# A change to a kernel

A Trainium2 kernel in raw Bass. Each change is traced through the code before it is run; then its result is given, and at the end why.

## The inputs

From the reference program:

~~~python
D_MODEL = 1024
BATCH = 1
SEQ = 256
DEPTH = 2
DEC_BATCH = 8
DEC_SEQ = 4
PAST_LEN = 2048
PAGE_SIZE = 128
GLA_HEADS = 4
GLA_DK = D_MODEL // 2
GLA_DV = D_MODEL
GLA_HDK = GLA_DK // GLA_HEADS
GLA_HDV = GLA_DV // GLA_HEADS
GLA_GATE_RANK = 16
GLA_TAU = 16.0
GLA_CHUNK = 64
GLA_SPLITS = [GLA_DK, 2 * GLA_DK, 2 * GLA_DK + GLA_DV, 2 * GLA_DK + 2 * GLA_DV]
GLA_IN = 2 * GLA_DK + 2 * GLA_DV + GLA_GATE_RANK
D_RNN = 1280
RG_BLOCKS = 8
RG_BLOCK = D_RNN // RG_BLOCKS
CONV_W = 4
RG_C = 8.0
PEER_HEADS = 8
PEER_NKEYS = 128
PEER_N = PEER_NKEYS * PEER_NKEYS
PEER_DQ = 256
PEER_DHALF = PEER_DQ // 2
PEER_TOPK = 16
PEER_TOKEN_BLOCK = 256
EPS = 1e-6
N_GLA = (DEPTH + 1) // 2
N_RG = DEPTH // 2
kernel_name = 'hybrid_gla_rglru_peer_step'
~~~

The reference program's inputs, by name, type and shape:

~~~text
x_prompt: float32 [1, 256, 1024]
x_sample: float32 [8, 4, 1024]
c_prompt: float32 [1, 1024]
c_sample: float32 [8, 1024]
state_gla: float32 [1, 8, 4, 128, 256]
state_rglru_h: float32 [1, 8, 1280]
state_rglru_conv: float32 [1, 8, 3, 1280]
ada_w: float32 [2, 1024, 6144]
ada_b: float32 [2, 6144]
norm_mix_g: float32 [2, 1024]
norm_ffn_g: float32 [2, 1024]
gla_w_in: float32 [1, 1024, 3088]
gla_w_gate2: float32 [1, 16, 512]
gla_b_gate: float32 [1, 512]
gla_onorm_g: float32 [1, 256]
gla_w_out: float32 [1, 1024, 1024]
rg_w_in: float32 [1, 1024, 2560]
rg_conv_w: float32 [1, 4, 1280]
rg_conv_b: float32 [1, 1280]
rg_w_a: float32 [1, 8, 160, 160]
rg_b_a: float32 [1, 1280]
rg_w_x: float32 [1, 8, 160, 160]
rg_b_x: float32 [1, 1280]
rg_lambda: float32 [1, 1280]
rg_w_out: float32 [1, 1280, 1024]
peer_w_q: float32 [2, 1024, 2048]
peer_sub_keys: float32 [2, 8, 2, 128, 128]
peer_u: float32 [2, 16384, 1024]
peer_v: float32 [2, 16384, 1024]
final_norm_g: float32 [1024]
~~~

## The kernel

This version passes the check below. Parts that the changes do not touch are left out, as marked.

~~~python
from contextlib import ExitStack
import concourse.bass as bass
from concourse import mybir
F32 = mybir.dt.float32
F32R = mybir.dt.float32r
U32 = mybir.dt.uint32
BF16 = mybir.dt.bfloat16
ALU = mybir.AluOpType
ACT = mybir.ActivationFunctionType
AX_X = mybir.AxisListType.X
P = 128
D = 1024
KD = D // P
SEQ = 256
NB, NT = 8, 4
T = SEQ + NB * NT
NSEQ = 1 + NB
EPS = 1e-6
HEADS, HDV = 4, 256
CH = 64
NCH = SEQ // CH
# ... lines 22 to 24 left out
RT = DR // P
PH, TOPK, NKEY = 8, 16, 128
SLOTS = PH * TOPK
GROUPS = SEQ // 2
LATE = GROUPS // 2
EARLY = NKEY - LATE
POOL_LOWS = 56
PICKS = PH // 4 * TOPK
GRING = 3
GUSES = [len(range(b, 2 * PICKS, GRING)) for b in range(GRING)]
def spread(first, step):
    at = {}
# ... lines 37 to 43 left out
RING = 4
# ... lines 45 to 67 left out
for _c in range(NKEY):
    U0_ITEMS.append(("u", _c))
    for _g, _b in enumerate(ADA_BODIES):
        if _c - _b in ADA_AT:
            U0_ITEMS.append(("ada", (ADA_FIRST + _g) * KD + ADA_AT.index(_c - _b)))
U0_AT = {item: at for at, item in enumerate(U0_ITEMS)}
MIX_ADA = {j: [] for j in range(24)}
for _a in range(24):
    MIX_ADA[_a // 4 * 3 + max(0, _a % 4 - 1)].append(16 + _a)
MIX_ITEMS = []
# ... lines 78 to 86 stand in the diff
MIX_MODS = {10: 2, 16: 3, 20: 4}
U_LOADS = (len(U0_ITEMS), NKEY)
STREAM, SPLIT, LOWS, BANKED, RAW = {}, {}, {}, {}, {}
_n = _m = _l = _u = _r = 0
for _name, _c, _kind in SEGMENTS:
    STREAM[_name], SPLIT[_name], LOWS[_name], BANKED[_name], RAW[_name] = _n, _m, _l, _u, _r
    _n += {"ada_a": 0, "gla_in": len(MIX_ITEMS), "rg_in": len(RG_ITEMS), "uv0": len(U0_ITEMS) + NKEY}.get(_name, _c)
    _m += _c if _kind == "split" else 0
    _l += (_c - POOL_LOWS if _name[:2] == "uv" else _c) if _kind == "split" else 0
    _u += 0 if _name[:3] == "ada" else {"uv0": EARLY, "uv1": EARLY, "gla_out": 0, "rg_out": 0}.get(_name, _c)
    _r += _c if _name[:3] == "ada" else 0
def u_load(lay, c):
    at = U0_AT["u", c] if lay == 0 else c
    return at % RING, (STREAM[f"uv{lay}"] // RING + at // RING + 1) * 16
def mix_load(kind, c):
    at = MIX_AT[kind, c]
    return at % RING, (STREAM["gla_in"] // RING + at // RING + 1) * 16
def rg_load(kind, c):
    at = RG_AT[kind, c]
    return at % RING, (STREAM["rg_in"] // RING + at // RING + 1) * 16
def ada_load(a):
    at = U0_AT["ada", a]
# ... lines 109 to 114 left out
def build_step(nc, xt, ct, par, con, ada, gla_in, w_lr, w_gate2, gla_out, wq, keys, u_tab, u_rows, v_tab, rg_in, gates,
               rg_out, rg_tail, gla_state, h_state, conv_state,
               y_out, gla_p_out, gla_s_out, h_out, conv_p_out, conv_s_out):
    with ExitStack() as ctx:
        def sb(name, shape, dt=F32):
            return ctx.enter_context(nc.sbuf_tensor(name, shape, dt))
        def sem(name):
            return ctx.enter_context(nc.semaphore(name))
        hid_hi = sb("hid_hi", [P, KD, T], F32R)
        hid_lo = sb("hid_lo", [P, KD, T], F32R)
        raw = sb("raw", [P, RING, D])
        w_hi = sb("w_hi", [P, 2, D], F32R)
        w_lo = sb("w_lo", [P, 2, D], F32R)
        oh_lo = sb("oh_lo", [P, 2, 2, NKEY], F32R)
        oh_eq = sb("oh_eq", [P, 2, 2, NKEY], BF16)
        sel_w = sb("sel_w", [P, 2, T], F32R)
        sel_i = sb("sel_i", [P, 2, T])
        mod = sb("mod", [P, 2, 6, KD, NSEQ])
        parm = sb("parm", [P, PAR_N])
        const = sb("const", [P, 2 * P])
# ... lines 135 to 141 stand in the diff
            n = 1
            for d in dims:
                n *= d
# ... lines 145 to 158 left out
        hid = area(32256, KD, T)
        mean, root, newt = area(31392, T), area(31680, T), area(31968, T)
# ... lines 161 to 190 left out
        yb = area(2880, RT, T)
# ... lines 192 to 195 left out
        mult = xb
# ... lines 197 to 200 left out
        sp = area(21056, 9, RT)
# ... lines 202 to 233 left out
        def pcol(name, a=0, b=None):
            lo, hi = PAR_COLS[name]
            return parm[:, lo + a:hi if b is None else lo + b]
# ... lines 237 to 240 left out
        pu = ctx.enter_context(nc.psum_tensor("pu", [P, 4, 512], F32))
        pm = ctx.enter_context(nc.psum_tensor("pm", [P, 4, 512], F32))
        raw_full = [sem(f"raw_full{s}") for s in range(RING)]
        first_in = [sem(f"first_in{n}") for n in range(KD)]
# ... lines 245 to 250 stand in the diff
        split_used = sem("split_used")
        raw_used = sem("raw_used")
        gate_used = sem("gate_used")
        pu_evac = sem("pu_evac")
# ... lines 255 to 260 left out
        smp_low = sem("smp_low")
# ... lines 262 to 280 left out
        swa_ready = sem("swa_ready")
        scaled_ready = sem("scaled_ready")
        mix_added = sem("mix_added")
        vec = sem("vec")
        act_own = sem("act_own")
        (consts_in, ones_set, cond_ready, side_in, sq_ready, sum_ready, mean_ready, root_ready, hid_ready, hh_ready,
         hl_ready) = [sem(n) for n in (
            "consts_in", "ones_set", "cond_ready", "side_in", "sq_ready", "sum_ready", "mean_ready", "root_ready",
            "hid_ready", "hh_ready", "hl_ready")]
        (lr_ready, lrt_ready, z_ready, absz_ready, minz_ready, log_ready, cum_ready, exps_ready, dend_ready,
         edend_ready, ke_ready, q_ready, qk_ready, tr_ready, tr_evac, sc_ready, sc_masked, qm_zero, qm_ready,
         kem_ready, os_ready, os_evac, o_ready, o_evac, ds_ready, s_new, st_in, st_used, stn_ready, st_out,
         omean_ready, oroot_ready, oinv_ready, osc_ready, otr_ready, og_ready, og_low, gla_p_done) = [sem(n) for n in (
# ... lines 294 to 298 left out
        (rg_side, conv_vec, conv_own, conv_ready, tanh_ready, exp_a_ready, sqrt_ready, sp_ready, gelu_y, lame_ready, hs_ready,
         gate_evac, gx_ready, h_ready, hg_pool, hg_ready) = [
            sem(n) for n in ("rg_side", "conv_vec", "conv_own", "conv_ready", "tanh_ready", "exp_a_ready", "sqrt_ready",
                             "sp_ready", "gelu_y", "lame_ready", "hs_ready", "gate_evac", "gx_ready", "h_ready", "hg_pool",
# ... lines 303 to 310 left out
        HIGH_BEFORE = {"gla_in": 0, "gla_out": KD + 1, "wq0": 2 * KD + 2, "rg_in": 3 * KD + 3, "rg_out": 4 * KD + 4,
# ... lines 312 to 319 left out
        NORM_OF = {0: "gla_in", 1: "wq0", 2: "rg_in", 3: "wq1"}
# ... lines 321 to 325 left out
        def freed(eng, name, c, first_half=False):
            if first_half:
                eng.wait_ge(lo_pool, c + (int(name[2]) * POOL_LOWS + 1))
            else:
                eng.wait_ge(lo_done, c + (LOWS[name] + 1 - (POOL_LOWS if name[:2] == "uv" else 0)))
# ... lines 331 to 350 left out
        def _(sp_):
# ... lines 352 to 354 left out
            for n, name in enumerate(order):
# ... lines 356 to 381 left out
                elif name[:2] == "uv":
# ... lines 383 to 393 left out
                    else:
                        with sp_.Fori(1, (POOL_LOWS + RING) // RING) as i:
                            for s in range(RING):
                                freed(sp_, name, i * RING - RING + s, first_half=True)
                                sp_.dma_start(raw[:, s, :], u_tab[lay, i * RING + s]).then_inc(raw_full[s], 16)
                        with sp_.Fori((POOL_LOWS + RING) // RING, NKEY // RING) as i:
                            for s in range(RING):
                                freed(sp_, name, i * RING - RING + s)
                                sp_.dma_start(raw[:, s, :], u_tab[lay, i * RING + s]).then_inc(raw_full[s], 16)
                    def v_load(first, last):
                        with sp_.Fori(first, last) as i:
                            for s in range(RING):
                                freed(sp_, name, i * RING + (NKEY - RING + s))
                                sp_.dma_start(raw[:, s, :], v_tab[lay, i * RING + s]).then_inc(raw_full[s], 16)
# ... lines 408 to 412 left out
                elif total > RING:
                    with sp_.Fori(1, total // RING) as i:
                        for s in range(RING):
                            freed(sp_, name, i * RING - RING + s)
                            sp_.dma_start(raw[:, s, :], srcs[name][i * RING + s]).then_inc(raw_full[s], 16)
            for two in range(KD // 2):
                sp_.wait_ge(out_ready, 2 * two + 2)
                sp_.dma_start(y_out[:, 2 * two:2 * two + 2, :], hid[:, 2 * two:2 * two + 2, :]).then_inc(y_done, 16)
            sp_.wait_ge(y_done, 16 * KD // 2)
        @block.gpsimd
        def _(pool):
            def norm_samples(n, lay, j_shift):
                h_s = hid[:, :, SEQ:T].rearrange("p k (b t) -> p k b t", b=NB)
                x_s = x[:, :, SEQ:T].rearrange("p k (b t) -> p k b t", b=NB)
                root_s = root[:, SEQ:T].rearrange("p (b t) -> p b t", b=NB).unsqueeze(1).to_broadcast([P, KD, NB, NT])
# ... lines 428 to 430 left out
                pool.wait_ge(sum_ready, n + 1)
# ... lines 432 to 434 left out
                pool.tensor_tensor(h_s, h_s, root_s, ALU.mult).then_inc(smp_own, 1)
                pool.wait_ge(smp_own, 2 * n + 2)
# ... lines 437 to 445 stand in the diff
                pool.wait_ge(smp_low, 2 + 2 * lay)
                pool.wait_ge(x_out, 16 * (lay + 1))
# ... lines 448 to 452 left out
                def early_low(i, s, slot):
                    pool.wait_ge(hi_done, i * RING + (m0 + s + 1))
                    pool.tensor_tensor(w_lo[:, s % 2, :], raw[:, slot, :], w_hi[:, s % 2, :].bitcast(F32),
                                       ALU.subtract).then_inc(lo_pool, 1)
# ... lines 457 to 463 left out
                def pick(n):
                    b, rows = n % GRING, n % PICKS
# ... lines 466 to 471 left out
                    pool.indirect_dma_start(picked[b], None, u_rows if n < PICKS else v_rows,
                                            bass.IndirectOffsetOnAxis(ap=pick_id[:, rows:rows + 1], axis=0)).then_inc(picked_in[b], 16)
# ... lines 474 to 480 left out
                pool.wait_ge(split_used, m0 + EARLY - 1)
# ... lines 482 to 490 left out
                firsts(0, True)
                with pool.Fori(1, GROUPS // 2) as i:
# ... lines 493 to 498 stand in the diff
                pool.dma_start(s_in[:, b, :], gla_state[b]).then_inc(st_in, 16)
            pool.wait_ge(exps_ready, 2)
# ... lines 501 to 523 left out
            pool.memset(ones, 1.0).then_inc(ones_set, 1)
# ... lines 525 to 534 left out
            pool.wait_ge(pu_evac, BANKED["rg_in"] + RT)
# ... lines 536 to 573 left out
        def _(act):
            own = [0]
            def link(ins):
                own[0] += 1
                ins.then_inc(act_own, 1)
                act.wait_ge(act_own, own[0])
# ... lines 580 to 588 left out
            def ada_half(g, half, acc):
# ... lines 590 to 593 left out
                act.activation(ada_row[:], acc[:, half * P:half * P + P], ACT.Copy).then_inc(ada_row_ready, 1)
            def ada_bias(g, turned):
                act.wait_ge(ada_tr, 2 * g + 2)
                for kk in range(KD):
                    at = kk % 2 * P + kk // 2 * 32
                    last = act.activation(mod[:, g // 6, g % 6, kk, :], turned[:, at:at + NSEQ], ACT.Identity,
                                          bias=pcol("ada_b", g * KD + kk, g * KD + kk + 1))
# ... lines 601 to 607 left out
            def high(s4, s2, full):
                act.wait_ge(raw_full[s4], full)
                act.activation(w_hi[:, s2, :], raw[:, s4, :], ACT.Copy).then_inc(hi_done, 1)
            def project(name, dest):
                total, m0, n0 = counts[name], SPLIT[name], STREAM[name]
                def group(i, first):
                    for s in range(2 if first else 0, 4):
                        act.wait_ge(split_used, i * 4 + (m0 + s - 1))
                        if not (first and s < 2):
                            act.activation(dest[:, i * 4 + (s - 2), :], pu[:, (s - 2) % 4, 0:T], ACT.Copy).then_inc(pu_evac, 1)
# ... lines 618 to 622 left out
                for s in range(2):
                    act.wait_ge(split_used, m0 + total - 1 + s)
                    act.activation(dest[:, total - 2 + s, :], pu[:, 2 + s, 0:T], ACT.Copy).then_inc(pu_evac, 1)
            def next_high(n, c):
                m, n0 = SPLIT[NORM_OF[n]], STREAM[NORM_OF[n]]
                if m + c >= 2:
                    act.wait_ge(split_used, m + c - 1)
                if n == 0:
                    slot, full = mix_load("w", c)
                    high(slot, c, full)
# ... lines 633 to 649 stand in the diff
                    act.activation(hid_hi[:, kk, 0:SEQ], hid[:, kk, 0:SEQ], ACT.Identity,
                                   bias=mod[:, lay, j_shift, kk, 0:1]).then_inc(hh_ready, 1)
            def out_ahead(name):
                for c in range(2):
                    act.wait_ge(split_used, SPLIT[name] + c - 1)
                    high(c, c, (STREAM[name] // RING + 1) * 16)
            def project_out(name, n):
                m0, n0 = SPLIT[name], STREAM[name]
                for c in range(2, KD):
                    act.wait_ge(split_used, m0 + c - 1)
# ... lines 660 to 666 left out
            def peer(lay):
# ... lines 668 to 673 left out
                for n in range(9):
                    act.wait_ge(s_ready, lay * 9 + n + 1)
                    act.activation(scor[n // 4][:, 4 * (n % 4):4 * (n % 4) + 4, :],
                                   pm[:, n % 4, :].rearrange("p (a n) -> p a n", a=4), ACT.Copy).then_inc(s_evac, 1)
# ... lines 678 to 682 left out
                m0, g0 = SPLIT[name], lay * GROUPS
                full0 = (STREAM[name] // RING + 1) * 16
                def gelu(tile, s):
                    act.activation(acts[:, bass.ds(tile, 1), :], pu[:, s % 4, 0:SEQ].unsqueeze(1),
                                   ACT.Gelu_apprx_tanh).then_inc(pu_evac, 1)
                def gelu_in_place(s):
                    act.activation(pu[:, s % 4, 0:SEQ], pu[:, s % 4, 0:SEQ], ACT.Gelu_apprx_tanh).then_inc(u_gelu, 1)
# ... lines 690 to 699 left out
                def u_early_ada(c):
                    act.wait_ge(split_used, m0 + c - 1)
                    slot, full = u_load(0, c)
# ... lines 703 to 706 left out
                def second_hot(i, s, first):
                    for r in range(2):
                        if not (first and s == 0):
                            act.wait_ge(oh_used, i * 8 + (g0 + 2 * s + r - 1))
                        for t in range(2):
                            last = act.activation(oh_b[:, r, t, :], iota, ACT.Abs, scale=-1.0,
                                                  bias=sel_i[:, 1, bass.ds(i * 16 + (4 * s + 2 * r + t), 1)])
                        last.then_inc(abs_done, 1)
                        act.wait_ge(abs_done, i * 8 + (g0 + 2 * s + r + 1))
                        act.activation(oh_b[:, r], oh_b[:, r].bitcast(F32), ACT.Relu, bias=1.0,
                                       scale=-1.0).then_inc(ob_act, 1)
# ... lines 718 to 729 left out
                def u_late_ada(n):
# ... lines 731 to 737 left out
                    slot, full = u_load(0, c)
# ... lines 739 to 762 left out
                def sample_step(c):
# ... lines 764 to 767 left out
                    if c == SGELU_AT:
                        act.wait_ge(dot_done, (lay + 1) * PICKS)
                        act.activation(pick_g, pick_u, ACT.Gelu_apprx_tanh).then_inc(sgelu_ready, 1)
                    for n in MIX_SCALE_AT.get(c, ()):
# ... lines 772 to 774 left out
                        act.activation(src if n else mix_acc, src, ACT.Identity,
                                       scale=pick_wa[:, n:n + 1]).then_inc(scaled_ready, 1)
# ... lines 777 to 791 left out
                    with act.Fori(1, LATE // 4) as i:
                        u_late(i, False)
# ... lines 794 to 800 stand in the diff
                for half in range(2):
                    act.wait_ge(v_bank, lay * 3 + 2 * half + 1)
                    act.activation(v_tok_out[:, 2 * half, :], pm[:, 2 * half, :], ACT.Copy).then_inc(v_evac_act, 1)
# ... lines 804 to 806 left out
            act.wait_ge(consts_in, 32)
            root_table()
            ada_half(0, 0, pu[:, ADA_BANK[0], :])
            norm_root(0)
            ada_half(0, 1, pu[:, ADA_BANK[0], :])
# ... lines 812 to 817 left out
            def evac(n):
                act.wait_ge(tr_ready, n + 1)
                kind, c, bank = TR[n]
                rows, width = 64, 256 if kind == "kes" else 512
                dst = {"v0": lambda: v_tok[:, c, 0:512], "v1": lambda: v_tok[:, c, 512:1024], "ke": lambda: ke_tok[:, c, :],
                       "vs": lambda: v_s, "kes": lambda: ke_s}[kind]()
                act.activation(dst, pm[0:rows, bank, 0:width], ACT.Copy).then_inc(tr_evac, 1)
            def o_copy(c):
                act.wait_ge(o_ready, c + 1)
                act.activation(o_sq[c], pm[:, O_BANK[c], :], ACT.Square)
                act.activation(o_tok[c], pm[:, O_BANK[c], :], ACT.Copy).then_inc(o_evac, 1)
            def gate_step(j):
                if j == 5:
                    act.wait_ge(lr_ready, 1)
                    act.activation(lr_t, pm[0:RANK, 0, 0:T], ACT.Copy).then_inc(lrt_ready, 1)
# ... lines 833 to 840 left out
                if j == 8:
                    act.activation(e_neg, e_neg, ACT.Ln, bias=1.0).then_inc(log_ready, 1)
# ... lines 843 to 853 left out
            for j in range(24):
                if j >= 2:
                    out_tile(j - 2)
                    ring_at, full = mix_load("w", j)
# ... lines 858 to 866 left out
                if j == 20:
# ... lines 868 to 871 left out
                    act.activation(o_s, pu[:, 3, 0:HDV], ACT.Copy).then_inc(os_evac, 1)
# ... lines 873 to 875 left out
                if j == 22:
# ... lines 877 to 879 left out
                    act.activation(o_root, o_mean, ACT.Abs_reciprocal_sqrt).then_inc(oroot_ready, 1)
                    act.wait_ge(oinv_ready, 1)
                    for n in range(2 * NCH + 1):
                        part = o_s if n == 2 * NCH else o_tok[n // 2][:, n % 2 * HDV:n % 2 * HDV + HDV]
                        act.activation(part, part, ACT.Identity, scale=o_root[:, n:n + 1]).then_inc(osc_ready, 1)
            m_out = SPLIT["gla_out"]
            out_tile(22)
            act.wait_ge(split_used, m_out - 1)
            high(0, 0, (STREAM["gla_out"] // RING + 1) * 16)
            out_tile(23)
            act.wait_ge(split_used, m_out)
            for kk in range(KD):
                if kk == 3:
                    act.wait_ge(og_ready, KD + 2)
                    act.activation(hid_hi[:, :, SEQ:T], gt[:, :, SEQ:T], ACT.Copy).then_inc(hh_ready, 1)
                act.wait_ge(og_ready, OG_AT[kk] + 1)
                act.activation(hid_hi[:, kk, 0:SEQ], gt[:, kk, 0:SEQ], ACT.Copy).then_inc(hh_ready, 1)
# ... lines 897 to 907 left out
            act.wait_ge(mod_ready, 12)
            norm_high(2, 1, 0)
# ... lines 910 to 916 stand in the diff
                high(at, c % 2, full)
            def sigmoids(gate, dst, bias):
                for o in range(RT):
                    act.wait_ge(gate_used, gate * RT + o + 1)
                    act.activation(dst[:, o, :], pm[:, (gate * RT + o) % 4, 0:T], ACT.Sigmoid,
                                   bias=pcol(bias, o, o + 1)).then_inc(gate_evac, 1)
            def tanhs(first, last):
                for o in range(first, last):
                    act.activation(mult[:, o, :], g_r[:, o, :], ACT.Tanh, scale=sp[:, 7, o:o + 1]).then_inc(tanh_ready, 1)
            for c in range(2, 15):
                rg_step(c)
# ... lines 928 to 952 stand in the diff
            for kk in range(KD):
                if kk == 2:
# ... lines 955 to 959 left out
                act.activation(hid_hi[:, kk, :], yb[:, kk, :], ACT.Copy).then_inc(hh_ready, 1)
# ... lines 961 to 969 left out
        def _(pe):
# ... lines 971 to 980 left out
            def square_sum(n, kk):
                pe.wait_ge(sq_ready, n * KD + kk + 1)
                last = mm(pm[:, 0, 0:T], ones, hid[:, kk, :], start=(kk == 0), stop=(kk == KD - 1))
                if kk == KD - 1:
                    last.then_inc(sum_ready, 1)
            def ada_chunk(a, slot, full, acc):
                kk = a % KD
                pe.wait_ge(raw_full[slot], full)
# ... lines 989 to 1041 left out
            def peer(lay):
# ... lines 1043 to 1066 left out
                m0, n0, u0, l0, g0 = SPLIT[name], lay * NKEY, BANKED[name], LOWS[name], lay * GROUPS
# ... lines 1068 to 1183 left out
            def turns(n):
# ... lines 1185 to 1194 left out
                else:
                    for h in range(HEADS):
                        rows = slice(h // 2 * 32, h // 2 * 32 + 32)
# ... lines 1198 to 1238 left out
            def gla_piece(j):
# ... lines 1240 to 1263 left out
                if j == 15:
# ... lines 1265 to 1270 left out
                    for h in range(HEADS):
                        rows = slice(h // 2 * 32, h // 2 * 32 + 32)
# ... lines 1273 to 1373 left out
            def rg_gate(gate):
                pe.wait_ge(conv_ready, 1)
                for c in range(4 * gate, 4 * gate + 4):
                    sg, part = c // 2 % 2, c % 2
                    slot, full = rg_load("g", c)
# ... lines 1379 to 1396 left out
            for o in range(KD):
# ... lines 1398 to 1410 left out
                last.then_inc(split_used, 1)
# ... lines 1412 to 1416 left out
            pe.wait_ge(ones_set, 3)
# ... lines 1418 to 1420 left out
        def _(dve):
            own = [0]
            tt_, ts, stt = dve.tensor_tensor, dve.tensor_scalar, dve.scalar_tensor_tensor
            def link(ins):
                own[0] += 1
                ins.then_inc(vec, 1)
                dve.wait_ge(vec, own[0])
# ... lines 1428 to 1433 left out
            def low(m, s4, s2, l2=None):
                dve.wait_ge(hi_done, m + 1)
                tt_(w_lo[:, s2 if l2 is None else l2, :], raw[:, s4, :], w_hi[:, s2, :].bitcast(F32), ALU.subtract).then_inc(lo_done, 1)
# ... lines 1437 to 1443 left out
            def next_low(n, c):
                low(SPLIT[NORM_OF[n]] + c, mix_load("w", c)[0] if n == 0 else c, c)
            def moving_low(src, name):
                dve.wait_ge(hh_ready, HIGH_BEFORE[name] + 1)
                tt_(hid_lo[:], src, hid_hi[:].bitcast(F32), ALU.subtract).then_inc(hl_ready, 1)
            def norm_inverse(n):
                dve.wait_ge(sum_ready, n + 1)
                ts(mean, pm[:, 0, 0:T], 1.0 / D, EPS, ALU.mult, ALU.add).then_inc(mean_ready, 1)
                dve.wait_ge(mean_ready, n + 1)
                dve.wait_ge(root_ready, n + 1)
                link(tt_(newt, root, root, ALU.mult))
                link(stt(newt, newt, -0.5, mean, ALU.mult, ALU.mult))
                stt(root, newt, 1.5, root, ALU.add, ALU.mult).then_inc(inv_ready, 1)
                dve.wait_ge(inv_ready, n + 1)
            def norm_coef(n, gain, lay, j_shift):
                stt(coef[:], mod[:, lay, j_shift + 1], 1.0, bc(gain, P, KD, NSEQ), ALU.add,
                    ALU.mult).then_inc(coef_ready, 1)
                dve.wait_ge(coef_ready, n + 1)
            def norm_apply(n, lay, j_shift):
                name, shift = NORM_OF[n], lambda kk: mod[:, lay, j_shift, kk, 0:1]
# ... lines 1464 to 1476 stand in the diff
                    next_low(0, 0)
                for kk in range(KD - 2 if n else 0, KD):
# ... lines 1479 to 1481 left out
            def inverse_root(r, m, t):
                link(tt_(t, r, r, ALU.mult))
                link(stt(t, t, -0.5, m, ALU.mult, ALU.mult))
                link(stt(r, t, 1.5, r, ALU.add, ALU.mult))
            def residual(kk, mixed, x_in, lay, j_gate):
                stt(x[:, kk, 0:SEQ], mixed[:, 0:SEQ], mod[:, lay, j_gate, kk, 0:1], x_in[:, kk, 0:SEQ], ALU.mult, ALU.add)
                part = newt[:, kk * 32:kk * 32 + 32]
                link(tt_(part.rearrange("p (b t) -> p b t", b=NB), mixed[:, SEQ:T].rearrange("p (b t) -> p b t", b=NB),
                         bc(mod[:, lay, j_gate, kk, 1:NSEQ], P, NB, NT), ALU.mult))
                tt_(x[:, kk, SEQ:T], x_in[:, kk, SEQ:T], part, ALU.add).then_inc(x_ready, 1)
# ... lines 1492 to 1498 left out
            def out_rows(name, n, lay, j_gate):
                m0 = SPLIT[name]
                for c in range(2, KD):
# ... lines 1502 to 1504 left out
                    dve.wait_ge(split_used, m0 + c - 1)
                    residual(c - 2, pu[:, (c - 2) % 4, 0:T], x, lay, j_gate)
                for c in (KD - 2, KD - 1):
                    dve.wait_ge(split_used, m0 + c + 1)
                    residual(c, pu[:, c % 4, 0:T], x, lay, j_gate)
                    next_low(n, c - KD + 2)
            def top16(values, n, width, out, out_i):
                for part in range(2):
# ... lines 1513 to 1518 left out
                    if part == 0:
# ... lines 1520 to 1522 left out
            def mods(first, last):
                for g in range(first, last):
                    dve.wait_ge(ada_tr, 2 * g + 2)
                    by_half = "p (part half) b -> p part half b"
                    turned = pu[:, ADA_BANK[g], 2 * P:4 * P].rearrange("p (half part b) -> p part half b", half=2, part=4)
                    j = 1 - g if g < 2 else g
# ... lines 1529 to 1548 stand in the diff
                dve.wait_ge(s_evac, lay * 9 + (4, 8, 9)[tt])
                top16(scor[tt], 2 * heads_n, NKEY, val, idx)
                dve.tensor_copy(idx_f[:, 0:2 * heads_n], idx[:, 0:2 * heads_n])
# ... lines 1552 to 1560 left out
                tt_(by_head, best[:, 0:heads_n], best[:, 0:heads_n, 0:1].to_broadcast([P, heads_n, TOPK]),
                    ALU.subtract).then_inc(shift_ready, 1)
# ... lines 1563 to 1583 left out
            def peer(lay):
# ... lines 1585 to 1591 left out
                m0, n0, u0, g0, l0 = SPLIT[name], lay * NKEY, BANKED[name], lay * GROUPS, lay * LATE
# ... lines 1593 to 1664 left out
                dve.wait_ge(split_used, m0 + EARLY - 1)
# ... lines 1666 to 1677 left out
                low(m0 + NKEY, 0, 0)
                weight_low(0, n0, 0)
                dve.wait_ge(w_made, g0 + GROUPS)
                dve.wait_ge(u_gelu, l0 + LATE)
                product(NKEY - 1, 3)
# ... lines 1683 to 1690 stand in the diff
                dve.wait_ge(s_mix, lay + 1)
                by_seq = "p k (b t) -> p k b t"
                part = area(33792, KD, NB * NT)
                link(tt_(part.rearrange(by_seq, b=NB), pu[:, 3, 0:256].rearrange("p (k b t) -> p k b t", k=KD, b=NB),
                         bc(mod[:, lay, 5, :, 1:NSEQ], P, KD, NB, NT), ALU.mult))
                tt_(x[:, :, SEQ:T], x2[:, :, SEQ:T], part, ALU.add).then_inc(xs_ready, 1)
                for half in range(2):
                    if half == 0:
                        dve.wait_ge(v_bank, lay * 3 + 2)
                    else:
                        dve.wait_ge(split_used, m0 + 2 * NKEY)
# ... lines 1702 to 1706 left out
            dve.wait_ge(consts_in, 32)
# ... lines 1708 to 1714 left out
            def state_chunk(c):
# ... lines 1716 to 1719 left out
                for h in range(HEADS):
# ... lines 1721 to 1723 left out
                    else:
                        stt(s_pr[:, h, :], s_pr[:, h, :], e_pos[:, h, end:end + 1], add, ALU.mult, ALU.add).then_inc(s_new, 1)
# ... lines 1726 to 1731 left out
            def gla_step(j):
# ... lines 1733 to 1771 left out
                if j == 17:
# ... lines 1773 to 1776 left out
                    for p in range(2):
                        rows = slice(p * 32, p * 32 + 32)
# ... lines 1779 to 1818 left out
            for e in range(2):
                turned = pm[:, 0, e * P:e * P + P].rearrange("p (h t) -> p h t", h=HEADS)
                tile = gt.rearrange("p (h e) t -> p h e t", e=2)[:, :, e, SEQ:T]
                stt(tile, turned, pcol("onorm_g", e, e + 1), tile, ALU.mult, ALU.mult).then_inc(og_ready, 1)
            hh0 = HIGH_BEFORE["gla_out"]
            for kk in range(KD):
                if kk == 1:
                    dve.wait_ge(hh_ready, hh0 + 4)
                    tt_(hid_lo[:, :, SEQ:T], gt[:, :, SEQ:T], hid_hi[:, :, SEQ:T].bitcast(F32), ALU.subtract).then_inc(og_low, 1)
                dve.wait_ge(hh_ready, hh0 + kk + (1 if kk < 3 else 2))
                tt_(hid_lo[:, kk, 0:SEQ], gt[:, kk, 0:SEQ], hid_hi[:, kk, 0:SEQ].bitcast(F32), ALU.subtract).then_inc(hl_ready, 1)
# ... lines 1830 to 1838 left out
            m0, cw = SPLIT["rg_in"], pcol("conv_w")
            def conv_tile(o):
                dve.wait_ge(pu_evac, BANKED["rg_in"] + o + 1)
                link(ts(xc[:, o, :], xb[:, o, :], cw[:, 3 * RT + o:3 * RT + o + 1], pcol("conv_b", o, o + 1),
                        ALU.mult, ALU.add))
                for tap in range(3):
                    back = 3 - tap
                    link(stt(xc[:, o, back:SEQ], xb[:, o, 0:SEQ - back], cw[:, tap * RT + o:tap * RT + o + 1],
                             xc[:, o, back:SEQ], ALU.mult, ALU.add))
            def rg_low(c):
                low(m0 + c, rg_load("w", c)[0], c % 2)
            for c in range(2, 15):
                rg_low(c)
                if 3 <= c < 3 + RT:
# ... lines 1853 to 1860 stand in the diff
                dve.wait_ge(exp_a_ready, HALF * half + HALF)
                dve.wait_ge(sqrt_ready, half + 1)
                link(stt(m, a, 1.0, m, ALU.add, ALU.mult))
                dve.memset(a[:, :, 0:1], 0.0)
                link(dve.memset(m[:, :, 0:1], 1.0))
                dve.wait_ge(gx_ready, HALF * half + HALF)
                link(tt_(m, m, xi, ALU.mult))
                a0, b0, h_in = samples(a)[:, :, :, 0], samples(m)[:, :, :, 0], h0[:, tiles, :]
                link(tt_(h_in, a0, h_in, ALU.mult))
                link(tt_(b0, b0, h_in, ALU.add))
                link(dve.memset(a0, 0.0))
# ... lines 1872 to 1896 stand in the diff
            dve.tensor_copy(hl_out[:, :, 0:1], g_r[:, :, SEQ - 1:SEQ])
            dve.tensor_copy(hl_out[:, :, 1:NSEQ], samples(g_r)[:, :, :, NT - 1]).then_inc(hs_ready, 1)
# ... lines 1899 to 1901 left out
            for kk in range(KD):
                stt(hid[:, kk, :], x[:, kk, :], pcol("final_g", kk, kk + 1), root, ALU.mult, ALU.mult).then_inc(out_ready, 1)
_PARAMS = ["xt", "ct", "par", "con", "ada", "gla_in", "w_lr", "w_gate2", "gla_out", "wq", "keys", "u_tab", "u_rows", "v_tab",
           "rg_in", "gates", "rg_out", "rg_tail", "gla_state", "h_state", "conv_state"]
_OUTS = [("y", (P, KD, T)), ("gla_p", (P, HEADS, HDV)), ("gla_s", (NB, P, D)), ("h", (P, RT, NSEQ)),
# ... lines 1907 to 1913 left out
        kk, n = a.shape[0] // P, a.shape[1] // P
# ... lines 1915 to 1983 left out
~~~

## The check

Each version is built for the chip and then run in the instruction-level simulator with its race detector on. The run must end, and the outputs must be finite and agree with the reference within bounds. A version can fail by a data race, a semaphore race, a deadlock, NaN or inf, wrong values, a read of memory that it has not written, or a refusal by the build. The simulator fills memory that was never written with NaN and refuses most reads of bytes that still belong to an earlier tile.

## Change 1, to the kernel above

~~~diff
--- before.py
+++ after.py
@@ -78,9 +78,10 @@
 for _c in range(24):
     MIX_ITEMS += [("w", _c)] + [("ada", _a) for _a in MIX_ADA[_c]]
 MIX_AT = {item: at for at, item in enumerate(MIX_ITEMS)}
-RG_PLAN = [("w", _c) for _c in range(13)] + [("g", 0)] + [("w", _c) for _c in range(13, 18)] + [("g", 1), ("w", 18), ("w", 19)]
-RG_ITEMS = ([("w", _c) for _c in range(15)] + [("g", _c) for _c in range(4)] + [("w", _c) for _c in range(15, 20)]
-            + [("g", _c) for _c in range(4, 8)])
+RG_PLAN = [("w", _c) for _c in range(13)] + [("g", 0)] + [("w", _c) for _c in range(13, 17)] + [("g", 1)]
+RG_PLAN += [("w", _c) for _c in range(17, 20)]
+RG_ITEMS = ([("w", _c) for _c in range(15)] + [("g", _c) for _c in range(4)] + [("w", _c) for _c in range(15, 19)]
+            + [("g", _c) for _c in range(4, 8)] + [("w", 19)])
 RG_AT = {item: at for at, item in enumerate(RG_ITEMS)}
 ADA_BANK = (0, 1, 2, 3, 2)
 MIX_ROW = {7: (2, 0), 9: (2, 1), 13: (3, 0), 15: (3, 1), 18: (4, 0), 19: (4, 1)}
@@ -135,7 +136,7 @@
         cond = sb("cond", [P, KD, NSEQ])
         coef = sb("coef", [P, KD, NSEQ])
         ada_row = sb("ada_row", [P, P])
-        warm = sb("warm", [P, 1])
+        eps = sb("eps", [P, 1])
         arena = sb("arena", [P, NKEY * T])
         x_keep = nc.dram_tensor("x_keep", [P, KD, T], F32).ap()
         def area(at, *dims, dt=F32, parts=P):
@@ -245,6 +246,7 @@
         cond_in = sem("cond_in")
         const_in = sem("const_in")
         x_in = sem("x_in")
+        eps_set = sem("eps_set")
         hid_full = sem("hid_full")
         hi_done = sem("hi_done")
         lo_done = sem("lo_done")
@@ -283,9 +285,9 @@
         mix_added = sem("mix_added")
         vec = sem("vec")
         act_own = sem("act_own")
-        (consts_in, ones_set, cond_ready, side_in, sq_ready, sum_ready, mean_ready, root_ready, hid_ready, hh_ready,
+        (consts_in, ones_set, cond_ready, side_in, sq_ready, sum_ready, root_ready, hid_ready, hh_ready,
          hl_ready) = [sem(n) for n in (
-            "consts_in", "ones_set", "cond_ready", "side_in", "sq_ready", "sum_ready", "mean_ready", "root_ready",
+            "consts_in", "ones_set", "cond_ready", "side_in", "sq_ready", "sum_ready", "root_ready",
             "hid_ready", "hh_ready", "hl_ready")]
         (lr_ready, lrt_ready, z_ready, absz_ready, minz_ready, log_ready, cum_ready, exps_ready, dend_ready,
          edend_ready, ke_ready, q_ready, qk_ready, tr_ready, tr_evac, sc_ready, sc_masked, qm_zero, qm_ready,
@@ -437,9 +439,10 @@
                 if n == 0:
                     pool.wait_ge(mod_ready, 2)
                 pool.tensor_tensor(h_s, h_s, shift_s, ALU.add).then_inc(smp_ready, 1)
-                pool.wait_ge(hh_ready, HIGH_BEFORE[NORM_OF[n]] + 3)
-                pool.tensor_tensor(hid_lo[:, :, SEQ:T], hid[:, :, SEQ:T], hid_hi[:, :, SEQ:T].bitcast(F32),
-                                   ALU.subtract).then_inc(smp_low, 1)
+                if n == 0:
+                    pool.wait_ge(hh_ready, HIGH_BEFORE[NORM_OF[n]] + 3)
+                    pool.tensor_tensor(hid_lo[:, :, SEQ:T], hid[:, :, SEQ:T], hid_hi[:, :, SEQ:T].bitcast(F32),
+                                       ALU.subtract).then_inc(smp_low, 1)
             def peer_pool(lay):
                 m0, g0 = SPLIT[f"uv{lay}"], lay * GROUPS
                 pool.wait_ge(hl_ready, LOW_BEFORE[f"wq{lay}"] + KD)
@@ -493,6 +496,7 @@
                     firsts(i, False)
                 for n in range(GRING, 2 * PICKS):
                     pick(n)
+            pool.memset(eps[:], EPS).then_inc(eps_set, 1)
             pool.memset(ones, 1.0).then_inc(ones_set, 1)
             norm_samples(0, 0, 0)
             for b in range(NB):
@@ -633,17 +637,20 @@
                 else:
                     high(c, c, (n0 // RING + 1) * 16)
             def root_table():
-                act.activation(warm[:], pcol("final_g", 0, 1), ACT.Abs_reciprocal_sqrt)
+                act.activation(mean[:, T - 1:T], pcol("final_g", 0, 1), ACT.Abs_reciprocal_sqrt)
             def norm_root(n):
-                act.wait_ge(mean_ready, n + 1)
-                act.activation(root, mean, ACT.Abs_reciprocal_sqrt).then_inc(root_ready, 1)
+                if n == 0:
+                    act.wait_ge(eps_set, 1)
+                act.wait_ge(sum_ready, n + 1)
+                act.activation(root, pm[:, 0, 0:T], ACT.Abs_reciprocal_sqrt, scale=1.0 / D,
+                               bias=eps[:, 0:1]).then_inc(root_ready, 1)
             def square(n, kk):
                 if n:
                     act.wait_ge(x_ready, (n - 1) * KD + kk + 1)
                 act.activation(hid[:, kk, :], x[:, kk, :], ACT.Square).then_inc(sq_ready, 1)
             def norm_high(n, lay, j_shift):
                 for kk in range(KD):
-                    if kk == 2:
+                    if kk == (1 if n else 2):
                         act.wait_ge(smp_ready, n + 1)
                         act.activation(hid_hi[:, :, SEQ:T], hid[:, :, SEQ:T], ACT.Copy).then_inc(hh_ready, 1)
                     act.wait_ge(hid_ready, n * KD + kk + 1)
@@ -794,7 +801,7 @@
                 for c in range(NKEY):
                     v_step(c)
                     sample_step(c)
-                    if lay == 0 and c == 121:
+                    if lay == 0 and c == 119:
                         act.activation(sp[:, 1, :], pcol("lam"), ACT.Abs).then_inc(lame_ready, 1)
                         act.wait_ge(lame_ready, 1)
                         act.activation(sp[:, 1, :], sp[:, 1, :], ACT.Exp, scale=-1.0).then_inc(lame_ready, 1)
@@ -910,7 +917,7 @@
             rows, m_rg = area(0, 2 * RT, T), SPLIT["rg_in"]
             def rg_evac(c):
                 act.wait_ge(split_used, m_rg + c + 1)
-                act.activation(rows[:, c, :], pu[:, c % 4, 0:T], ACT.Copy if c < 18 else ACT.Gelu_apprx_tanh).then_inc(pu_evac, 1)
+                act.activation(rows[:, c, :], pu[:, c % 4, 0:T], ACT.Copy if c < 17 else ACT.Gelu_apprx_tanh).then_inc(pu_evac, 1)
             def rg_step(c):
                 rg_evac(c - 2)
                 at, full = rg_load("w", c)
@@ -928,25 +935,24 @@
             sigmoids(0, g_r, "b_a")
             act.wait_ge(sp_ready, 1)
             act.wait_ge(gate_evac, RT)
-            tanhs(0, 5)
-            rg_step(15)
-            tanhs(5, 8)
-            rg_step(16)
-            tanhs(8, RT)
-            rg_step(17)
+            tanhs(0, RT)
+            rg_evac(13)
             for o in range(RT):
                 act.activation(av[:, o, :], g_r[:, o, :], ACT.Exp, scale=sp[:, 8, o:o + 1]).then_inc(exp_a_ready, 1)
-            rg_step(18)
             act.wait_ge(tanh_ready, RT)
             for half in range(2):
                 tiles = slice(half * HALF, half * HALF + HALF)
                 act.activation(mult[:, tiles, :], mult[:, tiles, :], ACT.Sqrt).then_inc(sqrt_ready, 1)
-            rg_step(19)
+            rg_evac(14)
+            rg_evac(15)
             sigmoids(1, g_i, "b_x")
-            act.wait_ge(pu_evac, BANKED["rg_in"] + 18)
-            act.activation(yb[:, 0:8, :], yb[:, 0:8, :], ACT.Gelu_apprx_tanh).then_inc(gelu_y, 1)
+            rg_evac(16)
+            act.wait_ge(pu_evac, BANKED["rg_in"] + 17)
+            act.activation(yb[:, 0:7, :], yb[:, 0:7, :], ACT.Gelu_apprx_tanh).then_inc(gelu_y, 1)
+            rg_evac(17)
             rg_evac(18)
             full_out = (STREAM["rg_out"] // RING + 1) * 16
+            act.wait_ge(lo_done, LOWS["rg_in"] + 20)
             high(0, 0, full_out)
             rg_evac(19)
             act.wait_ge(split_used, SPLIT["rg_out"])
@@ -1447,12 +1453,9 @@
                 dve.wait_ge(hh_ready, HIGH_BEFORE[name] + 1)
                 tt_(hid_lo[:], src, hid_hi[:].bitcast(F32), ALU.subtract).then_inc(hl_ready, 1)
             def norm_inverse(n):
-                dve.wait_ge(sum_ready, n + 1)
-                ts(mean, pm[:, 0, 0:T], 1.0 / D, EPS, ALU.mult, ALU.add).then_inc(mean_ready, 1)
-                dve.wait_ge(mean_ready, n + 1)
                 dve.wait_ge(root_ready, n + 1)
-                link(tt_(newt, root, root, ALU.mult))
-                link(stt(newt, newt, -0.5, mean, ALU.mult, ALU.mult))
+                link(stt(newt, root, -0.5 / D, root, ALU.mult, ALU.mult))
+                link(stt(newt, pm[:, 0, 0:T], D * EPS, newt, ALU.add, ALU.mult))
                 stt(root, newt, 1.5, root, ALU.add, ALU.mult).then_inc(inv_ready, 1)
                 dve.wait_ge(inv_ready, n + 1)
             def norm_coef(n, gain, lay, j_shift):
@@ -1464,13 +1467,17 @@
                 def scaled(kk):
                     return stt(hid[:, kk, 0:SEQ], x[:, kk, 0:SEQ], coef[:, kk, 0:1], root[:, 0:SEQ], ALU.mult, ALU.mult)
                 def low_part(kk):
-                    dve.wait_ge(hh_ready, HIGH_BEFORE[name] + kk + (1 if kk < 2 else 2))
+                    dve.wait_ge(hh_ready, HIGH_BEFORE[name] + kk + (1 if kk < (1 if n else 2) else 2))
                     stt(hid_lo[:, kk, 0:SEQ], hid[:, kk, 0:SEQ], shift(kk), hid_hi[:, kk, 0:SEQ].bitcast(F32),
                         ALU.add, ALU.subtract).then_inc(hl_ready, 1)
                 for kk in range(KD):
                     scaled(kk).then_inc(hid_ready, 1)
                     if n and kk >= 2:
                         low_part(kk - 2)
+                    if n and kk == 2:
+                        dve.wait_ge(hh_ready, HIGH_BEFORE[name] + 2)
+                        tt_(hid_lo[:, :, SEQ:T], hid[:, :, SEQ:T], hid_hi[:, :, SEQ:T].bitcast(F32),
+                            ALU.subtract).then_inc(smp_low, 1)
                 if n == 0:
                     mods(1, 2)
                     dve.wait_ge(mod_ready, 2)
@@ -1529,20 +1536,29 @@
                     tt_(mod[:, j // 6, j % 6].rearrange(by_half, half=2), turned[:, :, :, 0:NSEQ],
                         bc(pcol("ada_b", j * KD, j * KD + KD), P, KD, NSEQ).rearrange(by_half, half=2),
                         ALU.add).then_inc(mod_ready, 1)
-            def decay_scale():
-                dve.wait_ge(lame_ready, 2)
-                link(ts(sp[:, 2, :], sp[:, 1, :], 2.0, None, ALU.add))
-                link(dve.reciprocal(sp[:, 2, :], sp[:, 2, :]))
-                link(tt_(sp[:, 3, :], sp[:, 1, :], sp[:, 2, :], ALU.mult))
-                link(tt_(sp[:, 4, :], sp[:, 3, :], sp[:, 3, :], ALU.mult))
-                link(ts(sp[:, 5, :], sp[:, 4, :], 1.0 / 17, 1.0 / 15, ALU.mult, ALU.add))
-                for odd in (13, 11, 9, 7, 5, 3, 1):
+            def decay_terms(*odds):
+                for odd in odds:
                     link(tt_(sp[:, 5, :], sp[:, 5, :], sp[:, 4, :], ALU.mult))
                     link(ts(sp[:, 5, :], sp[:, 5, :], 1.0 / odd, None, ALU.add))
-                link(tt_(sp[:, 5, :], sp[:, 5, :], sp[:, 3, :], ALU.mult))
-                link(ts(sp[:, 6, :], pcol("lam"), -4.0, 0.0, ALU.mult, ALU.max))
-                link(stt(sp[:, 7, :], sp[:, 5, :], 8.0, sp[:, 6, :], ALU.mult, ALU.add))
-                ts(sp[:, 8, :], sp[:, 7, :], -2.0, None, ALU.mult).then_inc(sp_ready, 1)
+            def decay_scale(part):
+                if part == 0:
+                    dve.wait_ge(lame_ready, 2)
+                    link(ts(sp[:, 2, :], sp[:, 1, :], 2.0, None, ALU.add))
+                    link(dve.reciprocal(sp[:, 2, :], sp[:, 2, :]))
+                    link(tt_(sp[:, 3, :], sp[:, 1, :], sp[:, 2, :], ALU.mult))
+                    link(tt_(sp[:, 4, :], sp[:, 3, :], sp[:, 3, :], ALU.mult))
+                if part == 1:
+                    link(ts(sp[:, 5, :], sp[:, 4, :], 1.0 / 17, 1.0 / 15, ALU.mult, ALU.add))
+                    decay_terms(13, 11)
+                if part == 2:
+                    decay_terms(9, 7, 5)
+                if part == 3:
+                    decay_terms(3, 1)
+                    link(tt_(sp[:, 5, :], sp[:, 5, :], sp[:, 3, :], ALU.mult))
+                if part == 4:
+                    link(ts(sp[:, 6, :], pcol("lam"), -4.0, 0.0, ALU.mult, ALU.max))
+                    link(stt(sp[:, 7, :], sp[:, 5, :], 8.0, sp[:, 6, :], ALU.mult, ALU.add))
+                    ts(sp[:, 8, :], sp[:, 7, :], -2.0, None, ALU.mult).then_inc(sp_ready, 1)
             def route(lay, tt):
                 heads_n = PH if tt < 2 else 2
                 slots_n = heads_n * TOPK
@@ -1683,8 +1699,8 @@
                 for c in range(NKEY):
                     v_step(c)
                     sample_step(c)
-                    if lay == 0 and c == 122:
-                        decay_scale()
+                    if lay == 0 and 121 <= c < 126:
+                        decay_scale(c - 121)
                 dve.wait_ge(x_back, 16 * (lay + 1))
                 if lay == 0:
                     dve.wait_ge(mod_ready, 12)
@@ -1853,8 +1869,6 @@
                     conv_tile(c - 3)
                 if c == 2 + RT:
                     dve.engine_nop().then_inc(conv_vec, 1)
-            for c in range(15, 20):
-                rg_low(c)
             def recur(half):
                 tiles = slice(half * HALF, half * HALF + HALF)
                 a, m, xi, h = av[:, tiles, :], mult[:, tiles, :], g_i[:, tiles, :], g_r[:, tiles, :]
@@ -1872,25 +1886,32 @@
                 flat = "p a t -> p (a t)"
                 dve.tensor_tensor_scan(h.rearrange(flat), a.rearrange(flat), m.rearrange(flat), 0.0, ALU.mult,
                                        ALU.add).then_inc(h_ready, 1)
-            recur(0)
+            for c in range(15, 20):
+                at, full = rg_load("w", c)
+                dve.wait_ge(raw_full[at], full)
+                dve.wait_ge(split_used, m0 + c - 1)
+                dve.tensor_copy(w_hi[:, c % 2, :], raw[:, at, :]).then_inc(hi_done, 1)
+                rg_low(c)
+                if c == 18:
+                    recur(0)
             recur(1)
             low(SPLIT["rg_out"], 0, 0)
             dve.wait_ge(h_ready, 2)
             dve.wait_ge(gelu_y, 1)
             def times_h(o):
-                if o >= 8:
+                if o >= 7:
                     dve.wait_ge(pu_evac, BANKED["rg_in"] + RT + o + 1)
                 tt_(yb[:, o, :], yb[:, o, :], g_r[:, o, :], ALU.mult).then_inc(hg_ready, 1)
             def turned_low(kk):
                 dve.wait_ge(hh_ready, HIGH_BEFORE["rg_out"] + kk + 1)
                 tt_(hid_lo[:, kk, :], yb[:, kk, :], hid_hi[:, kk, :].bitcast(F32), ALU.subtract).then_inc(hl_ready, 1)
-            times_h(5)
             for kk in range(3):
                 turned_low(kk)
-                if kk < 2:
-                    times_h(6 + kk)
+                times_h(5 + kk)
+            for kk in range(3, 6):
+                turned_low(kk)
             low(SPLIT["rg_out"] + 1, 1, 1)
-            for kk in range(3, KD):
+            for kk in range(6, KD):
                 turned_low(kk)
             for o in (8, 9):
                 times_h(o)
~~~

### Trace

1. Hunks, in order.
 - RG_PLAN and RG_ITEMS: gate 1 moves after w16, and w19 loads last.
 - `warm` becomes `eps`; semaphore `eps_set` is added and `mean_ready` dropped.
 - Pool: the sample low part runs only for n == 0; `eps` gets a memset.
 - ACT: root_table writes `mean[:, T-1:T]`; norm_root reads pm bank 0; norm_high puts samples at kk 1 for n > 0; Exp moves to c 119.
 - ACT in rg: Gelu evacuation from c 17, w15..w19 splits removed, `lo_done` wait added.
 - DVE: new Newton form, smp_low for n > 0, decay_scale in five parts, high copies for w15..w19, recur(0) inside that loop, and times_h/turned_low reordered.

2. RG_ITEMS by hand: w0..w14 at 0..14, g0..g3 at 15..18, w15..w18 at 19..22, g4..g7 at 23..26, w19 at 27. The slots are w15→3, w16→0, w17→1, w18→2, g4→3, g5→0, g6→1, g7→2, w19→3. All 28 items remain, so later STREAM bases do not move. RG_PLAN has 20 w and 2 g.

3. Can loads and consumers block each other? g6 needs slot 1 freed by low(w17), and g7 needs slot 2 freed by low(w18). The DVE copy of w18 waits `split_used, m0 + 17`, meaning w16 is consumed. The plan runs w16 before gate 1, and DVE performs c 18 before recur(0), so gate 1 gets its weights. w19 needs g4 used and copies at `m0 + 18`, meaning w17 is consumed. w17 follows gate 1 on PE. No cycle here.

4. PSUM evacuation: ACT's rg_step(2..14) evacuates 0..12. PE w16 needs bank 0 free of w12, which is done. w17 needs w13 evacuated by `rg_evac(13)`, and w18 and w19 need 14 and 15, both ahead of sigmoids(1). `rg_evac(15)` needs w15, which depends on DVE's c 15. `rg_evac(16)` follows sigmoids(1), which need gate 1, itself after w16. recur(0) waits gx_ready 5, exp_a_ready and sqrt_ready, and none of their visible producers waits on w19. ACT's `lo_done, LOWS["rg_in"] + 20` needs DVE c 19 after recur(0), whose ACT inputs are issued earlier. It runs through.

5. Semaphore `hi_done` now has two writers. ACT gives it through w14; DVE's low(w14) waited m0+15 before the DVE copy of w15. Could ACT's rg_out increment mix with DVE's? `act.wait_ge(lo_done, LOWS["rg_in"] + 20)` stands before `high(0, 0, full_out)`, and low(w19) itself waits for the w19 copy. The increments stay ordered.

6. w_hi reuse: c 15 writes half 1 after `m0 + 14`, when w13 is consumed; c 19 writes it after w17. high(0) for rg_out follows rg_evac(18), whose wait m_rg+19 frees half 0. `low` waits for the same-engine copy through hi_done, as the Trainium skill's VectorE page requires for a DVE read after a DVE write. An FP32R output from DVE is already the form of `w_lo`, and the low part subtracts whatever high was stored.

7. Does rg_out's load into slot 3 wait for low(w19), where g7 used to be last there? The loader and its helper (lines 331 to 381) are left out. MIX_ITEMS already mixes w and ada in the ring, so a per-item rule is plausible, but this stays unseen and open.

8. Gelu counts: rows 10..16 are yb 0..6, evacuated by Copy, and `pu_evac ... + 17` covers them before the in-place Gelu on 0:7. Row 17 is yb 7, Gelu on evacuation. times_h(7) waits BANKED+10+8 = 18 increments, which is row 17. No row gets Gelu twice.

9. Tail order on DVE: turned_low(0) needs ACT's copy of yb 0, whose product is not among times_h 5..9, so it is made elsewhere (hg_pool suggests Pool). times_h(5), (6), (7) come before turned_low(3), (4), (5) respectively. `low(+1)` now follows turned_low(5). ACT's kk == 2 block is hidden, yet a high there needs split_used, which does not depend on DVE's low(+1). No cycle shows in printed lines.

10. Norm arithmetic: newt = root·(-0.5/D)·root; then (sum + D·EPS)·newt = -0.5·mean·root²; plus 1.5, times root. This equals the old form. One operand of the second stt is PSUM, which is legal. ACT computes sum/D + eps as its argument; bias `eps[:, 0:1]` is a [128,1] pointer, written by Pool and waited by `eps_set`.

11. Bank 0 of pm is read by both ACT and DVE: a collision? DVE waits `root_ready, n + 1`, attached to ACT's read, so they are apart. ACT waits sum_ready on PE's last matmul. The next PE work on that bank in the printed lines is lr, scores or gates, each needing normalised hid after inv_ready; that covers DVE's later read.

12. root_table's new target is arena word 31679. `mean` has no other printed reader now. The first call precedes other use. Calls elsewhere are hidden; near the end of V, ACT's high of the last rows waits split_used two rows back, so even if activation row 123 lies there, it would already be consumed after the loop. A call placed earlier cannot be judged.

13. Norm samples for n ≥ 1: the hh_ready order is kk0 = +1, samples = +2, kk1 = +3. low_part(0) waits +1, low_part(1) waits +3, low_part(2) waits +4: correct. DVE's smp_low waits +2. Pool's hid write reaches DVE through smp_ready and hh_ready. ACT at kk 1 waits on Pool, which needs only results made before scaled(0), as far as printed. PE's hh_ready waits are hidden; a T-wide matmul needs samples already at kk 0, and +3 covers the same three parts in either order.

14. smp_low counts: Pool gives 1, DVE then 2, 3, 4. `pool.wait_ge(smp_low, 2 + 2 * lay)` needs 2 and 4, from norms 1 and 3. These are separated by whole projections, so no increments compete.

15. decay_scale: c 121..125 give parts 0..4; the odds 13, 11, 9, 7, 5, 3, 1 are all present and every step before the last is linked. Part 0 waits lame_ready 2 from ACT at c 119, earlier than before. `sp` sits at words 21056..21145, so if activation rows are 256 wide this is row 82, long consumed by c 119. sp_ready is given once.

16. Semaphores: one added, one removed; SBUF is unchanged in size. `ones_set` keeps its count.

17. Weighing: no printed fault. The riskiest new access is the DVE write of w_hi for w15..w19 with its shared hi_done, closed by the split_used waits and by the added `lo_done` wait. What remains is the unseen loader guard on slot 3, and the unseen PE waits. The forecast is a pass.

Verdict before the run: it passes the check (chance of passing: 79 in 100).

### Result

The version passed the check. It also gave the right result on a Trainium2 chip.

## Why change 1 passed

A near version failed with a data race:

~~~text
PsumBankConflict: PSUM bank conflict (core 0): Activation READ(pm) and the earlier DVE READ(pm) both use PSUM bank 4, partitions 0-31, and nothing orders them: the earlier instruction is DVE instruction #1 and engine Activation is only synchronized with DVE instructions through #0.
[cut]
~~~

From that version to this one:

~~~diff
--- before.py
+++ after.py
@@ -286,7 +286,7 @@
         vec = sem("vec")
         act_own = sem("act_own")
-        (consts_in, ones_set, cond_ready, side_in, sq_ready, sum_ready, mean_ready, root_ready, hid_ready, hh_ready,
+        (consts_in, ones_set, cond_ready, side_in, sq_ready, sum_ready, root_ready, hid_ready, hh_ready,
          hl_ready) = [sem(n) for n in (
-            "consts_in", "ones_set", "cond_ready", "side_in", "sq_ready", "sum_ready", "mean_ready", "root_ready",
+            "consts_in", "ones_set", "cond_ready", "side_in", "sq_ready", "sum_ready", "root_ready",
             "hid_ready", "hh_ready", "hl_ready")]
         (lr_ready, lrt_ready, z_ready, absz_ready, minz_ready, log_ready, cum_ready, exps_ready, dend_ready,
@@ -638,5 +638,5 @@
                     high(c, c, (n0 // RING + 1) * 16)
             def root_table():
-                act.activation(newt[:, 0:1], pcol("final_g", 0, 1), ACT.Abs_reciprocal_sqrt)
+                act.activation(mean[:, T - 1:T], pcol("final_g", 0, 1), ACT.Abs_reciprocal_sqrt)
             def norm_root(n):
                 if n == 0:
@@ -1454,10 +1454,7 @@
                 tt_(hid_lo[:], src, hid_hi[:].bitcast(F32), ALU.subtract).then_inc(hl_ready, 1)
             def norm_inverse(n):
-                dve.wait_ge(sum_ready, n + 1)
-                ts(mean, pm[:, 0, 0:T], 1.0 / D, EPS, ALU.mult, ALU.add).then_inc(mean_ready, 1)
-                dve.wait_ge(mean_ready, n + 1)
                 dve.wait_ge(root_ready, n + 1)
-                link(tt_(newt, root, root, ALU.mult))
-                link(stt(newt, newt, -0.5, mean, ALU.mult, ALU.mult))
+                link(stt(newt, root, -0.5 / D, root, ALU.mult, ALU.mult))
+                link(stt(newt, pm[:, 0, 0:T], D * EPS, newt, ALU.add, ALU.mult))
                 stt(root, newt, 1.5, root, ALU.add, ALU.mult).then_inc(inv_ready, 1)
                 dve.wait_ge(inv_ready, n + 1)
~~~

The likeliest place to break is `pm[:, 0, 0:T]`, the sum of squares, which two engines now read. ACT's `norm_root` waits `sum_ready` and reads it. DVE's `norm_inverse` first waits `root_ready, n + 1`, an increment attached to ACT's read, and only then runs `link(stt(newt, pm[:, 0, 0:T], D * EPS, newt, ALU.add, ALU.mult))`. The two reads cannot overlap.

The near version kept DVE's `ts(mean, pm[:, 0, 0:T], ...)` behind `sum_ready` alone. ACT's read waited on the same semaphore and no longer on `mean_ready`, so nothing ordered them. The message names that pair of engines: Activation READ(pm) against the earlier DVE READ(pm), bank 4, which fits `pm` placed after the four banks of `pu`. The listing of instruction ids is not printed, but this `ts` is the only DVE read of `pm` that the repair removes. The other change on the way, the target of `root_table`, does not touch `pm`.

The deciding rule is in the message and the Trainium skill's PSUM page: two engines on one bank and quadrant at once collide, reads against reads included. Before the change the same `ts` was safe, because ACT read `mean` only after `mean_ready` and never touched this bank in `norm_root`.

The Newton form stays equal: (sum + D·EPS)·(-0.5/D)·root² is -0.5·mean·root².

The trace in hindsight. The forecast was right. Step 11 decided it: it asked about both engines reading bank 0 of `pm` and closed that with `root_ready, n + 1`, the exact order whose absence broke the near version. Step 10 supports it on values. 

Step 17 ranked the `w_hi` copies as riskiest, and the near run points at step 11's bank instead. Steps 7, 9, 12 and 13 lean on left-out lines, and step 11 also assumes what PE does next in that bank. The pass settles, in the simulator, the loader guard of slot 3 and the hidden PE waits; the separate chip run gave the right result.

To carry over. When a change makes a second engine read a PSUM bank directly, check that a wait or a chain of waits puts one engine's read after the other's, as a wait on a semaphore attached to the other's read does; a shared wait on the producer does not order two readers, and the bank rule counts reads against reads.
